# A change to a kernel

A Trainium2 kernel in Tile for eight cores. Each change is traced through the code before it is run; then its result is given, and at the end why.

## The inputs

From the reference program:

~~~python
D_MODEL = 1024
BATCH = 1
SEQ = 512
DEPTH = 1
D_MIX = D_MODEL
D_SSM = D_MIX // 2
D_FNO = D_MIX - D_SSM
SSM_GROUP = 16
N_SSM_GROUPS = D_SSM // SSM_GROUP
SSM_STATE = 64
N_FOURIER_GROUPS = 4
FOURIER_GROUP = D_FNO // N_FOURIER_GROUPS
DT_MIN = 1e-3
DT_MAX = 1e-1
PEER_HEADS = 8
PEER_NKEYS = 128
PEER_EXPERTS = PEER_NKEYS * PEER_NKEYS
PEER_TOPK = 16
PEER_QDIM = 256
PEER_HALF = PEER_QDIM // 2
PEER_BLOCK = 128
RMS_EPS = 1e-6
kernel_name = "hybrid_s5_fnet_peer_encoder_block"
~~~

The reference program's inputs, by name, type and shape, before any split over the cores:

~~~text
x: bfloat16 [1, 512, 1024]
norm1_g: bfloat16 [1, 1024]
w_in: bfloat16 [1, 1024, 1024]
ssm_a_re: bfloat16 [1, 2, 32, 64]
ssm_a_im: bfloat16 [1, 2, 32, 64]
ssm_log_step: bfloat16 [1, 2, 32]
ssm_b_re: bfloat16 [1, 2, 32, 64, 16]
ssm_b_im: bfloat16 [1, 2, 32, 64, 16]
ssm_c_re: bfloat16 [1, 2, 32, 16, 64]
ssm_c_im: bfloat16 [1, 2, 32, 16, 64]
ssm_d: bfloat16 [1, 32, 16]
w_glu: bfloat16 [1, 512, 512]
w_fourier: bfloat16 [1, 4, 128, 128]
w_out: bfloat16 [1, 1024, 1024]
norm2_g: bfloat16 [1, 1024]
w_query: bfloat16 [1, 1024, 2048]
sub_keys: bfloat16 [1, 8, 2, 128, 128]
expert_u: bfloat16 [1, 16384, 1024]
expert_v: bfloat16 [1, 16384, 1024]
final_g: bfloat16 [1024]
~~~

## The kernel

This version passes the check below. Parts that the changes do not touch are left out, as marked.

~~~python
import math
import ml_dtypes
import numpy as np
import concourse.bass as bass
from concourse import mybir
A = mybir.AluOpType
AF = mybir.ActivationFunctionType
BF = mybir.dt.bfloat16
F32 = mybir.dt.float32
U32 = mybir.dt.uint32
ET = mybir.EngineType
U16 = mybir.dt.uint16
PSUM = bass.MemoryType.PSUM
G8 = [list(range(8))]
ALL8 = ("core_a", "core_b", "hbm")
MAGIC = 12582912.0
NEG = -3.0e38
SEGS = [(0, 1, 16), (1, 1, 8), (2, 2, 5), (4, 4, 3), (8, 8, 1)]
NCAND = sum(n * m for _, n, m in SEGS)
def input_shard_spec():
    return {
        "ssm_a_re": (None, None, ALL8, None),
# ... lines 23 to 65 left out
def kernel(tc, ins, outs):
    nc = tc.nc
    V, P, S, T = nc.vector, nc.gpsimd, nc.scalar, nc.tensor
# ... lines 69 to 75 left out
    SIZE = {BF: 2, F32: 4, U32: 4}
    def bc(ap, dim, shape):
        return ap.unsqueeze(dim).to_broadcast(shape)
    def pe_t(o, i, idn):
        T.transpose(o, i, idn)
    with (
# ... lines 82 to 84 left out
        tc.tile_pool(name="ps", bufs=2, space=PSUM) as pp,
        tc.tile_pool(name="dr", bufs=1, space=bass.MemoryType.DRAM) as dp,
        tc.manual_schedule(engines={ET.PE, ET.Activation, ET.DVE, ET.Pool}),
    ):
        def ps_tp():
            return pp.tile([128, 1024], BF, name="tp", tag="tp")
        def ps_mm():
            return pp.tile([128, 512], F32, name="mm", tag="mm")
        def ps_acc(dt=F32):
            return pp.tile([128, 512 if dt == F32 else 1024], dt, name="acc", tag="acc", bufs=4)
        def warm(n):
            w_ = ps_acc()
            for _ in range(n):
                T.matmul(w_[:, 0:512], lhsT=ident, rhs=cbf[:, 0:512], start=True, stop=True)
        class Region:
            def __init__(self, off, size):
                self.off, self.end = off, off + size
                self.cur = off
            def tile(self, name, shape, dt=F32):
                n = SIZE[dt]
                for d in shape[1:]:
                    n *= d
                n = (n + 31) // 32 * 32
                assert self.cur + n <= self.end, (name, self.cur + n - self.end)
                t_ = sp.tile(shape, dt, name=name, offset=self.cur)
                self.cur += n
                return t_
            def sub(self, size):
                r = Region(self.cur, size)
                self.cur += size
                assert self.cur <= self.end
                return r
            def again(self):
                return Region(self.off, self.end - self.off)
        mem = Region(0, 207 * 1024 + 864)
        K = 1024
        cbf = mem.tile("cbf", [128, 752], BF)
        cf = mem.tile("cf", [128, 192])
        ck = mem.tile("ck", [128, 328], BF)
        ident = cbf[:, 0:128]
        ut_off = mem.cur
        UT = mem.tile("UT", [128, 8, 2048], BF)
        h2T = mem.tile("h2T", [128, 8, 64], BF)
        x2 = mem.tile("x2", [128, 512])
        gfin = mem.tile("gfin", [64, 256], BF)
        mhalf = mem.tile("mhalf", [128, 4])
        kiota = mem.tile("kiota", [128, 128], U32)
        rH, rV, rU, rQ, rS, rW, rG, rT, rX = (
            mem.sub(8 * K), mem.sub(32 * K), mem.sub(32 * K), mem.sub(36 * K), mem.sub(5 * K),
            mem.sub(16 * K), mem.sub(8 * K), mem.sub(8 * K), mem.sub(8 * K))
        rM = mem
        x2d = dp.tile([64, 1024], F32, name="x2d")
        bm = rH.tile("bm", [128, 4, 2, 2, 128], BF)
        cm = rH.tile("cm", [128, 4, 2, 2, 128], BF)
        xT = rV.tile("xT", [128, 4, 8, 128], BF)
        win_s = rV.tile("win_s", [128, 8, 64], BF)
        win_f = rV.tile("win_f", [128, 8, 128], BF)
        winT = rV.tile("winT", [128, 1024], BF)
        W = rV.tile("W", [128, 8, 192], BF)
        rWt = rV.sub(4 * 2304)
        wtmp = [rWt.tile(f"w{i}", [128, 4, 9, 16]) for i in range(4)]
        wc = rV.tile("wc", [128, 4, 2, 8, 16], BF)
        rVa = rV.sub(4 * K + 640)
        rVc = rQ.again()
        U = [rU.tile(f"U{i}", [128, 4, 1024], BF) for i in range(4)]
        wq = rS.tile("wq", [128, 8, 256], BF)
        sk = rS.tile("sk", [128, 2, 128], BF)
        skT = rS.tile("skT", [128, 2, 128], BF)
        wout = rW.tile("wout", [128, 8, 1024], BF)
        wglu = rG.tile("wglu", [64, 8, 512], BF)
        tab = rT.tile("tab", [128, 4, 2, 512], BF)
        x_sb = rX.tile("x_sb", [128, 4, 1024], BF)
        xown = rM.tile("xown", [128, 512], BF)
        rMr = rM.sub(3 * K + 512)
        rMt = rM.sub(2 * K)
        lsr = rM.tile("lsr", [128, 4], BF)
        are = rM.tile("are", [128, 4], BF)
        aim = rM.tile("aim", [128, 4], BF)
        br = rM.tile("br", [128, 2, 4, 16], BF)
        cl = rM.tile("cl", [128, 2, 2, 64], BF)
        dv = rM.tile("dv", [128, 4], BF)
        grow = rM.tile("grow", [16, 128], BF)
        g12 = rM.tile("g12", [128, 16], BF)
        g1, g2 = g12[:, 0:8], g12[:, 8:16]
        gf4 = rM.tile("gf4", [4, 256], BF)
        wf_raw = rM.tile("wf_raw", [128, 64], BF)
        ztab = rM.tile("ztab", [128, 2])
        for g in range(2):
            src = ins["ssm_log_step"][0].rearrange("d (q g) -> g d q", g=2)[g]
            (nc.scalar, nc.sync)[g].dma_start(
                out=lsr[g * 64:(g + 1) * 64, :].rearrange("p (d q) -> p d q", d=2),
                in_=bc(src, 0, [64, 2, 2]),
            )
        for eng, t_, nm in ((nc.sync, aim, "ssm_a_im"), (nc.gpsimd, are, "ssm_a_re")):
            eng.dma_start(
                out=t_[:].rearrange("p (d q) -> p d q", d=2),
                in_=ins[nm][0].rearrange("d (q g) p -> (g p) d q", g=2),
            )
        V.memset(ztab[:], 0.0)
# ... lines 184 to 186 left out
        for ri, nm in ((0, "ssm_b_re"), (1, "ssm_b_im")):
            nc.gpsimd.dma_start(
                out=br[:, ri].rearrange("p (d q) c -> p d q c", d=2),
                in_=ins[nm][0].rearrange("d (q g) p c -> (g p) d q c", g=2),
            )
        xv = x.rearrange("(c tau lo) d -> lo c tau d", tau=4, lo=2)
        def load_x(th_):
            for lo in range(2):
                nc.sync.dma_start(out=x_sb[lo * 64:(lo + 1) * 64, 2 * th_:2 * th_ + 2, :],
                                  in_=xv[lo][:, 2 * th_:2 * th_ + 2, :])
        nc.sync.dma_start(out=cbf[:], in_=cbf_d[:])
        load_x(0)
        for i, nm in enumerate(("norm1_g", "norm2_g")):
            nc.sync.dma_start(out=grow[8 * i:8 * i + 8, :], in_=ins[nm][0].rearrange("(a p) -> a p", p=128))
        pid = nc.sync.partition_id()
        w_in = ins["w_in"][0].rearrange("(a p) c -> p a c", p=128)
        gpair = nc.s_assert_within((pid >> 1) * 128 + 512, 512, 896,
                                   skip_runtime_bounds_check_because="pid < 8")
        nc.sync.dma_start(out=win_f[:], in_=w_in[:, :, bass.ds(gpair, 128)])
        nc.sync.dma_start(out=wf_raw[:], in_=ins["w_fourier"][0, 0])
        nc.sync.dma_start(out=win_s[:], in_=w_in[:, :, bass.ds(pid * 64, 64)])
        for ri, nm in ((0, "ssm_c_re"), (1, "ssm_c_im")):
            nc.sync.dma_start(out=cl[:, ri, 0, :], in_=ins[nm][0].rearrange("d g c p -> (d g c) p"))
        load_x(1)
        for g in range(2):
            nc.sync.dma_start(out=dv[g * 64:g * 64 + 16], in_=ins["ssm_d"][0].rearrange("g c -> c g"))
        for i in range(4):
            nc.sync.dma_start(out=tab[:, i], in_=tab_d[:, i])
        ue = ins["expert_u"][0].rearrange("(b i p) d -> b i p d", p=128, i=4)
        def after(dma, inst):
            tc.add_manual_dep(dma.ins, inst.ins.name,
                              mybir.DependencyInfo(mybir.DependencyClass.Sync, mybir.DependencyReason.DATA),
                              reason="keeps the DMA queues free for an exchange")
        def load_u(b, inst=None):
            for i in range(4):
                d_ = nc.sync.dma_start(out=U[b][:, i, :], in_=ue[b, i])
                if inst is not None:
                    after(d_, inst)
        load_u(0)
        load_u(1)
        nc.sync.dma_start(out=wglu[:], in_=ins["w_glu"][0].rearrange("(r p) c -> p r c", p=64))
        nc.sync.dma_start(out=cf[:], in_=cf_d[:])
        nc.sync.dma_start(out=gf4[:], in_=ins["final_g"].rearrange("(a n) -> a n", n=256))
        for r2_ in range(4):
            nc.sync.dma_start(out=wout[:, r2_ * 2:r2_ * 2 + 2, :],
                              in_=ins["w_out"][0].rearrange("(a p) c -> p a c", p=128)[:, r2_ * 2:r2_ * 2 + 2, :])
        for dh in range(2):
            nc.sync.dma_start(
                out=xown[dh * 64:(dh + 1) * 64, :],
                in_=x[bass.ds(pid * 64, 64), dh * 512:(dh + 1) * 512],
            )
        def ut(n):
            e, x = n // 2 * 2, n % 2
            tpu_ = ps_acc(BF)
            for a in range(4):
                for i in range(2):
                    pe_t(tpu_[:, (a * 2 + i) * 128:(a * 2 + i + 1) * 128],
                         U[e // 4][:, e % 4 + i, (x * 4 + a) * 128:(x * 4 + a + 1) * 128], ident)
            return lambda evac: evac(out=UT[:, 4 * x:4 * x + 4, e * 128:(e + 2) * 128], in_=tpu_[:].rearrange("p (a k) -> p a k", a=4))
        P.memset(mhalf[:], -0.5)
        epst = rM.tile("epst", [128, 1])
        P.memset(epst[:], 1e-6)
        st = rM.tile("st", [128, 4, 2, 64], BF)
# ... lines 250 to 252 left out
        step = rM.tile("step", [128, 4])
        ar = rM.tile("ar", [128, 4])
        at = rM.tile("at", [128, 4])
        den = rM.tile("den", [128, 2, 4])
        tm = rM.tile("tm", [128, 4])
        ari = rM.tile("ari", [128, 2, 4])
        kix = ck[:].rearrange("p (a k) -> p a k", a=4)
        mag = rM.tile("mag", [128, 4, 20])
        S.activation(step[:], lsr[:], AF.Exp)
        V.tensor_tensor(out=ar[:], in0=are[:], in1=step[:], op=A.mult)
        V.tensor_tensor(out=mag[:], in0=bc(ar[:], 2, [128, 4, 20]), in1=kix[:, :, 0:20], op=A.mult)
        V.scalar_tensor_tensor(out=at[:], in0=aim[:], scalar=1.0 / (2 * math.pi), in1=step[:],
                               op0=A.mult, op1=A.mult)
        S.activation(mag[:], mag[:], AF.Exp)
        S.activation(ztab[:, 1:2], ztab[:, 0:1], AF.Sin)
        def trig(reg, lo_, n):
            an = reg.tile(f"an{n}", [128, 2, 4, n])
            rnd = reg.tile(f"rnd{n}", [128, 2, 4, n])
            return (
                lambda e: e.tensor_tensor(out=an[:, 0], in0=bc(at[:], 2, [128, 4, n]),
                                          in1=kix[:, :, lo_:lo_ + n], op=A.mult),
                lambda e: e.tensor_scalar(out=an[:, 1], in0=an[:, 0], scalar1=0.25, scalar2=None, op0=A.add),
                lambda e: e.tensor_scalar(out=rnd[:], in0=an[:], scalar1=MAGIC, scalar2=MAGIC, op0=A.add,
                                          op1=A.subtract),
                lambda e: e.tensor_tensor(out=an[:], in0=an[:], in1=rnd[:], op=A.subtract),
                lambda dst: S.activation(dst[:], an[:], AF.Sin, scale=6.2831845),
            )
        trs = rM.tile("trs", [128, 2, 4, 18])
        trr = rMr.tile("trr", [128, 2, 4, 64])
# ... lines 282 to 286 left out
        V.tensor_tensor(out=den[:, 0], in0=are[:], in1=are[:], op=A.mult)
        V.tensor_tensor(out=tm[:], in0=aim[:], in1=aim[:], op=A.mult)
        ts_[1](V)
        V.tensor_tensor(out=den[:, 0], in0=den[:, 0], in1=tm[:], op=A.add)
# ... lines 291 to 294 left out
        V.tensor_tensor(out=ari[:, 0], in0=are[:], in1=den[:, 0], op=A.mult)
        V.tensor_tensor(out=ari[:, 1], in0=aim[:], in1=den[:, 0], op=A.mult)
        ss = rM.tile("ss", [128, 4])
        rst = rM.tile("rst", [128, 4])
        junk = rMt.again().tile("junk", [128, 1024], BF)
        def xt(tau, tpx):
            for a in range(8):
                pe_t(tpx[:, a * 128:(a + 1) * 128], x_sb[:, tau, a * 128:(a + 1) * 128], ident)
            return lambda e: e(out=xT[:, tau].rearrange("p a t -> p (a t)"), in_=tpx[:])
        def sq(tau):
            S.activation(junk[:], x_sb[:, tau, :], AF.Square, accum_out=ss[:, tau:tau + 1])
        warm(4)
        xev0 = xt(0, ps_acc(BF))
        xev1 = xt(1, ps_acc(BF))
        sq(0)
        sq(1)
        cw_ps = ps_mm()
        cw = rM.tile("cw", [128, 128], BF)
        tpg = ps_tp()
        pe_t(tpg[:, 0:16], grow[:], ident[0:16, 0:16])
        tpw = [ps_tp(), ps_acc(BF)]
        T.matmul(cw_ps[:, 0:64], lhsT=cbf[:, 128:256], rhs=wf_raw[:], start=True, stop=True)
        T.matmul(cw_ps[:, 64:128], lhsT=cbf[:, 256:384], rhs=wf_raw[:], start=True, stop=True)
        for a in range(8):
            pe_t(tpw[a // 4][:, a % 4 * 128:(a % 4 + 1) * 128], win_f[:, a, :], ident)
        S.copy(out=cw[:], in_=cw_ps[:, 0:128])
        S.copy(out=winT[:, 0:512], in_=tpw[0][:, 0:512])
        xev0(S.copy)
        xev1(S.copy)
        pw = rM.tile("pw", [128, 2, 4, 18])
        npw = rM.tile("npw", [128, 2, 4, 9])
        V.tensor_tensor(out=pw[:, 1], in0=mag[:, :, 0:18], in1=trs[:, 0], op=A.mult)
        V.tensor_tensor(out=pw[:, 0], in0=mag[:, :, 0:18], in1=trs[:, 1], op=A.mult)
        t1 = rM.tile("t1", [128, 4, 4])
        cc_ = rM.tile("cc_", [128, 3, 4])
        V.tensor_tensor(out=t1[:, 1], in0=pw[:, 1, :, 17], in1=ari[:, 1], op=A.mult)
        V.tensor_tensor(out=t1[:, 3], in0=pw[:, 1, :, 17], in1=ari[:, 0], op=A.mult)
        V.scalar_tensor_tensor(out=t1[:, 0], in0=pw[:, 0, :, 17], scalar=-1.0, in1=ari[:, 0], op0=A.add, op1=A.mult)
        V.scalar_tensor_tensor(out=t1[:, 2], in0=pw[:, 0, :, 17], scalar=-1.0, in1=ari[:, 1], op0=A.add, op1=A.mult)
        V.tensor_tensor(out=cc_[:, 0], in0=t1[:, 0], in1=t1[:, 1], op=A.add)
        V.tensor_tensor(out=cc_[:, 2], in0=t1[:, 3], in1=t1[:, 2], op=A.subtract)
        V.tensor_tensor(out=cc_[:, 1], in0=t1[:, 2], in1=t1[:, 3], op=A.subtract)
        bb = rM.tile("bb", [128, 2, 4, 16])
        tb = rM.tile("tb", [128, 2, 4, 16])
        V.tensor_tensor(out=bb[:], in0=br[:], in1=cc_[:, 0].unsqueeze(1).unsqueeze(3).to_broadcast([128, 2, 4, 16]),
                        op=A.mult)
        V.tensor_tensor(out=tb[:], in0=br[:, ::-1], in1=bc(cc_[:, 1:3], 3, [128, 2, 4, 16]), op=A.mult)
        V.tensor_scalar(out=npw[:], in0=pw[:, :, :, 0:9], scalar1=-1.0, scalar2=None, op0=A.mult)
        V.tensor_tensor(out=bb[:], in0=bb[:], in1=tb[:], op=A.add)
        def outer(eng, o, scal, mat, n):
            eng.tensor_tensor(
                out=o, in0=bc(scal, 3, [128, 4, n, 16]), in1=bc(mat, 2, [128, 4, n, 16]), op=A.mult
            )
# ... lines 348 to 352 left out
        V.tensor_copy(out=g12[:], in_=tpg[:, 0:16])
        P.tensor_tensor(out=W[:, :, 0:64], in0=win_s[:], in1=bc(g1, 2, [128, 8, 64]), op=A.mult)
        V.tensor_copy(out=winT[:, 512:1024], in_=tpw[1][:, 0:512])
        warm(2)
        w2ps = [ps_mm(), ps_acc()]
        for a in range(8):
            T.matmul(w2ps[a // 4][:, (a % 4) * 128:(a % 4 + 1) * 128], lhsT=winT[:, a * 128:(a + 1) * 128], rhs=cw[:],
                     start=True, stop=True)
        V.tensor_tensor(out=wc[:, :, 0], in0=w1, in1=w2, op=A.subtract)
        tr_[2](V)
        V.tensor_copy(out=cl[:, :, 1, :], in_=cl[:, :, 0, :])
        xev2 = xt(2, ps_tp())
        xev3 = xt(3, ps_acc(BF))
        tpc = ps_tp()
        for ri in range(2):
# ... lines 368 to 373 left out
        csel = rVb.tile("csel", [128, 2, 4, 16])
# ... lines 375 to 380 left out
        V.tensor_tensor(out=wc[:, :, 1], in0=w3, in1=w4, op=A.add)
        xev3(V.tensor_copy)
        sq(2)
        sq(3)
        V.tensor_scalar(out=rst[:], in0=ss[:], scalar1=1.0 / 1024, scalar2=1e-6, op0=A.mult, op1=A.add)
        clm = rVb.tile("clm", [128, 4, 2, 9, 16], BF)
        rV2 = Region(rU.off + 16 * K, 9 * K)
        v1, v2, v3, v4 = [rV2.tile(f"v{i}", [128, 4, 9, 16]) for i in range(4)]
        outer(P, v3[:], npw[:, 1], csel[:, 0], 9)
        P.tensor_tensor(out=rst[:], in0=rst[:], in1=mhalf[:], op=A.pow)
        outer(P, v4[:], npw[:, 0], csel[:, 1], 9)
        P.tensor_tensor(out=clm[:, :, 1], in0=v3[:], in1=v4[:], op=A.add)
        tr_[3](V)
        zs = rM.tile("zs", [128, 2, 2, 4, 16], BF)
        zc = rM.tile("zc", [128, 4, 128], BF)
        zps = [ps_mm(), ps_mm()]
        def z(tau):
            zp = zps[tau // 2][:, (tau % 2) * 192:(tau % 2) * 192 + 192]
            for a in range(8):
                T.matmul(zp, lhsT=xT[:, tau, a, :], rhs=W[:, a, :], start=a == 0, stop=a == 7)
        def zev(tau):
            zp = zps[tau // 2][:, (tau % 2) * 192:(tau % 2) * 192 + 192]
            V.tensor_scalar(out=zs[:, :, :, tau, :], in0=zp[:, 0:64].rearrange("p (q g c) -> p q g c", q=2, g=2),
                            scalar1=rst[:, tau:tau + 1], scalar2=None, op0=A.mult)
        def zcev(tau):
            zp = zps[tau // 2][:, (tau % 2) * 192:(tau % 2) * 192 + 192]
            S.activation(zc[:, tau, :], zp[:, 64:192], AF.Copy, scale=rst[:, tau:tau + 1])
        def bmt(g):
            tpp = ps_tp()
            sl = slice(g * 64, (g + 1) * 64)
            for i in range(16):
                dq, ri, lo = i // 4, (i // 2) % 2, i % 2
                pe_t(tpp[sl, i * 64:(i + 1) * 64],
                     wc[sl, dq, ri, lo * 4:lo * 4 + 4, :].rearrange("p t c -> p (t c)"), ident[sl, sl])
            src = tpp[sl, :].rearrange("p (a k) -> p a k", k=64)
            dst = bm[sl, :, :, :, sl].rearrange("p a r l k -> p (a r l) k")
            if g:
                V.tensor_copy(out=dst, in_=src)
            else:
                S.copy(out=dst, in_=src)
        z(0)
        z(1)
        outer(V, v1[:], pw[:, 0, :, 0:9], csel[:, 0], 9)
        zev(0)
        zev(1)
        bmt(0)
# ... lines 427 to 433 left out
        for tau in range(4):
            zcev(tau)
        S.activation(ztab[:, 1:2], ztab[:, 0:1], AF.Gelu)
        ut(0)(S.copy)
        cosr = trr[:, 1]
        sinr = trr[:, 0]
        rXa = rX.again()
        p1, p2, ws, rbc = [rXa.tile(nm, [128, 4, 2, 64]) for nm in ("p1", "p2", "ws", "rbc")]
        tpu = ps_tp()
        for q in range(2):
            pe_t(tpu[:, q * 128:(q + 1) * 128], zs[:, q].rearrange("p g t c -> p (g t c)"), ident)
        ut1 = ut(1)
        uT = rM.tile("uT", [128, 2, 2, 64], BF)
        V.tensor_copy(out=uT[:].rearrange("p q l c -> p (q l c)"), in_=tpu[:, 0:256])
# ... lines 448 to 450 left out
        bbh = rM.tile("bbh", [128, 2, 4, 16], BF)
        V.tensor_copy(out=bbh[:], in_=bb[:])
        dgd = rM.tile("dgd", [128, 2, 16], BF)
        for g in range(2):
            d64, d16 = slice(g * 64, g * 64 + 64), slice(g * 64, g * 64 + 16)
            V.tensor_tensor(out=dgd[d64], in0=bc(ident[d64, d16], 1, [64, 2, 16]),
                            in1=bc(dv[d64].rearrange("p (q g) -> p g q", g=2)[:, g], 2, [64, 2, 16]), op=A.mult)
        xps = ps_mm()
        for d in range(2):
            for q in range(2):
                for ri in range(2):
                    dq = 2 * d + q
                    o = xps[:, (dq * 2 + ri) * 64:(dq * 2 + ri) * 64 + 64]
                    for lo in range(2):
                        r = uT[:, q, lo, :] if d == 0 else uT[:, q, lo, ::-1]
                        T.matmul(o, lhsT=bm[:, dq, ri, lo, :], rhs=r, start=lo == 0, stop=lo == 1)
        fps = ps_mm()
        def four(tau):
            for cs in range(2):
                T.matmul(fps[64:128, :], lhsT=zc[:, tau, cs * 64:(cs + 1) * 64], rhs=tab[:, tau, cs, :],
                         start=tau == 0 and cs == 0, stop=tau == 3 and cs == 1)
        four(0)
        kps = [ps_acc(), ps_acc()]
        for g in range(4):
            q, g2_ = g % 2, g // 2
            if g == 2:
                four(1)
            sl = slice(g2_ * 64, (g2_ + 1) * 64)
            def lh(d, ri):
                return bbh[sl, ri, 2 * d + q, :]
            def rh(d, ri, k0, k1):
                return clm[sl, 2 * d + q, ri, k0:k1, :].rearrange("p k c -> p (k c)")
            o = kps[g2_][0:16, q * 256:q * 256 + 240]
            for ri in range(2):
# ... lines 485 to 492 left out
        kb = rVb.tile("kb", [16, 4, 240], BF)
        for g in range(2):
            S.copy(out=kb[:, 2 * g:2 * g + 2], in_=kps[g][0:16, :].rearrange("p (q l) -> p q l", q=2)[:, :, 0:240])
            if g == 0:
                ut1(S.copy)
        for g in range(2):
            for d in range(2):
# ... lines 500 to 505 left out
        ysb = rWm.tile("ysb", [64, 8, 4, 16], BF)
        mix = rWm.tile("mix", [128, 8, 64], BF)
        mixT = rWm.tile("mixT", [128, 8, 64], BF)
        tt_ = rMt.again().tile("tt_", [128, 2, 2, 2, 128], BF)
        tps = [ps_acc(), ps_acc()]
        for g in range(2):
            for q in range(2):
# ... lines 513 to 515 left out
                        blk = g * 4 + tau
                        w0 = (7 - 2 * tau - lo) * 16
                        T.matmul(tps[q][:, col:col + 128],
                                 lhsT=cbf[0:16, 384 + 112 - blk * 16:384 + 240 - blk * 16],
                                 rhs=kb[:, 2 * g + q, w0:w0 + 128],
                                 start=tau == 0, stop=tau == 3)
        four(2)
        four(3)
        for q in range(2):
            S.copy(out=tt_[:, q].rearrange("p l g k -> p (l g k)"), in_=tps[q][:])
        xv4 = xps[:].rearrange("p (a r n) -> p a r n", a=4, r=2)
        cosb = bc(cosr, 2, [128, 4, 2, 64])
        V.tensor_tensor(out=p1[:], in0=xv4, in1=cosb, op=A.mult)
        V.tensor_tensor(out=p2[:, :, 0, :], in0=xv4[:, :, 1, :], in1=sinr, op=A.mult)
        V.scalar_tensor_tensor(out=p2[:, :, 1, :], in0=xv4[:, :, 0, :], scalar=-1.0, in1=sinr,
                               op0=A.mult, op1=A.mult)
        V.tensor_tensor(out=p1[:], in0=p1[:], in1=p2[:], op=A.add)
        V.tensor_tensor_scan(out=ws[:].rearrange("p a r n -> p (a r n)"),
                             data0=rbc[:].rearrange("p a r n -> p (a r n)"),
                             data1=p1[:].rearrange("p a r n -> p (a r n)"),
                             initial=0.0, op0=A.mult, op1=A.add)
        q1 = p1
        q2 = p2
        V.tensor_tensor(out=q1[:], in0=ws[:], in1=cosb, op=A.mult)
        V.scalar_tensor_tensor(out=q2[:, :, 0, :], in0=ws[:, :, 1, :], scalar=-1.0, in1=sinr,
                               op0=A.mult, op1=A.mult)
        P.tensor_tensor(out=q2[:, :, 1, :], in0=ws[:, :, 0, :], in1=sinr, op=A.mult)
        V.tensor_tensor(out=st[:, 0:2, :, 1:64].rearrange("p a r n -> p (a r) n"),
                        in0=q1[:, 0:2, :, 0:63].rearrange("p a r n -> p (a r) n"),
                        in1=q2[:, 0:2, :, 0:63].rearrange("p a r n -> p (a r) n"), op=A.add)
        V.tensor_tensor(out=st[:, 2:4, :, 62::-1].rearrange("p a r n -> p (a r) n"),
                        in0=q1[:, 2:4, :, 0:63].rearrange("p a r n -> p (a r) n"),
                        in1=q2[:, 2:4, :, 0:63].rearrange("p a r n -> p (a r) n"), op=A.add)
        S.activation(mix[64:128].rearrange("p s t -> p (s t)"), fps[64:128, :], AF.Copy)
        ut(2)(S.copy)
        yps = [ps_mm(), ps_acc()]
        for q in range(2):
            o = yps[q][0:64, 0:256]
            for d in range(2):
                for ri in range(2):
                    T.matmul(o, lhsT=st[:, 2 * d + q, ri, :],
                             rhs=cm[:, 2 * d + q, ri].rearrange("p g k -> p (g k)"),
                             start=d == 0 and ri == 0, stop=False)
        for q in range(2):
            o = yps[q][0:64, 0:256]
            for lo in range(2):
                T.matmul(o, lhsT=uT[:, q, lo, :], rhs=tt_[:, q, lo].rearrange("p g k -> p (g k)"),
                         start=False, stop=lo == 1)
            S.activation(ysb[:, :, 2 * q:2 * q + 2, :].rearrange("p t g c -> p g t c"),
                         o.rearrange("p (g t c) -> p g t c", g=2, t=8), AF.Gelu)
        tpy = [ps_tp(), ps_tp()]
        for t in range(8):
            pe_t(tpy[t // 4][0:64, t % 4 * 64:(t % 4 + 1) * 64], ysb[:, t].rearrange("p g c -> p (g c)"), ident[0:64, 0:64])
        mixv = mix[0:64].rearrange("p s (c t) -> p s c t", t=8)
        S.copy(out=mixv[:, :, :, 0:4], in_=tpy[0][0:64, 0:256].rearrange("p (t s c) -> p s c t", t=4, s=8))
        V.tensor_copy(out=mixv[:, :, :, 4:8],
                               in_=tpy[1][0:64, 0:256].rearrange("p (t s c) -> p s c t", t=4, s=8))
        with tc.collective(replica_groups=G8, shared_outs=[mixT[:]], sems=1) as cc:
            (sem,) = cc.sems
            n = cc.remote_dma_broadcast_einops(mixT[:], mix[:], remote_sem=sem, rearrange="R p S f -> S p R f")
            cc.wait_inc(sem, n, acquire=[mixT[:]])
        ut(3)(V.tensor_copy)
        ut(4)(S.copy)
        ut(5)(V.tensor_copy)
        ut(6)(S.copy)
        e1dep = P.iota(kiota[:], pattern=[[1, 128]], base=0, channel_multiplier=0)
        after(nc.sync.dma_start(out=wq[:], in_=ins["w_query"][0].rearrange("(a p) c -> p a c", p=128)), e1dep)
        after(nc.sync.dma_start(out=sk[:], in_=ins["sub_keys"][0, 0].rearrange("b k d -> k b d")), e1dep)
        load_u(2, e1dep)
        load_u(3, e1dep)
        rMr2 = rMr.again()
        sg = rMr2.tile("sg", [128, 4, 64], BF)
        y2 = rMr2.tile("y2", [128, 4, 64], BF)
        f2 = rMr2.tile("f2", [128, 4, 64], BF)
        for g in range(2):
            gs = slice(g * 64, g * 64 + 64)
            V.tensor_copy(out=y2[gs], in_=mixT[0:64, g::2, :])
            P.tensor_copy(out=f2[gs], in_=mixT[64:128, g::2, :])
        gps = ps_mm()
        for j in range(4):
            for r in range(8):
# ... lines 597 to 599 left out
        V.tensor_scalar(out=sg[:], in0=sg[:], scalar1=0.5, scalar2=0.5, op0=A.mult, op1=A.add)
        V.tensor_tensor(out=y2[:], in0=sg[:], in1=y2[:], op=A.mult)
        ops = [ps_mm(), ps_acc()]
        def proj(src, c0, nh):
            for j in range(4):
                for dh in range(2):
                    n0 = dh * 512 + nh * 256
                    T.matmul(ops[nh][dh * 64:(dh + 1) * 64, 0:256], lhsT=src[:, j, :],
                             rhs=wout[:, c0 + j, n0:n0 + 256], start=c0 + j == 4, stop=c0 + j == 3)
        proj(f2, 4, 0)
# ... lines 610 to 612 left out
        s2 = rM.tile("s2", [128, 2])
        jk2 = rMr2.tile("jk2", [128, 512], BF)
        for nh in range(2):
            ns = slice(nh * 256, nh * 256 + 256)
            V.tensor_tensor(out=x2[:, ns], in0=ops[nh][:, 0:256], in1=xown[:, ns], op=A.add)
            S.activation(jk2[:, ns], x2[:, ns], AF.Square, accum_out=s2[:, nh:nh + 1])
        ut(7)(S.copy)
        ut(8)(S.copy)
        sps = ps_mm()
        for nh in range(2):
            T.matmul(sps[:, 0:1], lhsT=cf[:, 0:128], rhs=s2[:, nh:nh + 1], start=nh == 0, stop=nh == 1)
        r2 = rM.tile("r2", [128, 1])
        V.tensor_scalar(out=r2[:], in0=sps[:, 0:1], scalar1=1e-6, scalar2=None, op0=A.add)
        ut(9)(S.copy)
        ut(10)(S.copy)
        P.tensor_tensor(out=r2[:], in0=r2[:], in1=mhalf[:, 0:1], op=A.pow)
        h2n = rMr2.tile("h2n", [128, 512], BF)
        rHa = rH.again()
        h2x = [rHa.tile(f"h2x{i}", [128, 8, 4, 64], BF) for i in range(2)]
        def h2a(a):
            return h2x[a % 4 // 2][:, :, a // 4 * 2 + a % 2, :]
        h2Tv = h2T[:].rearrange("p (i h j) t -> p i h j t", i=2, h=2)
        V.tensor_scalar(out=h2n[:], in0=x2[:], scalar1=r2[:], scalar2=None, op0=A.mult)
        tph = [ps_tp(), ps_tp()]
        for j in range(4):
# ... lines 638 to 643 left out
        with tc.collective(replica_groups=G8, shared_outs=[h2x[0][:], h2x[1][:]], sems=2) as cc:
            ns = [cc.remote_dma_broadcast_einops(
                h2x[i][:].rearrange("p r a t -> p r (a t)"), h2Tv[:, i].rearrange("p h j t -> p (h j t)"),
                remote_sem=cc.sems[i], repeat="R p f -> S p R f") for i in range(2)]
            for i in range(2):
                cc.wait_inc(cc.sems[i], ns[i], acquire=[h2x[i][:]])
        ut(11)(S.copy)
        ut(12)(V.tensor_copy)
        ut(13)(S.copy)
        ut(14)(V.tensor_copy)
        ut(15)(S.copy)
        for dh in range(2):
            after(nc.sync.dma_start(out=x2d[:, dh * 512:(dh + 1) * 512], in_=x2[dh * 64:(dh + 1) * 64, :]), h2dep)
        Vs = Region(rV.off, 32 * K).tile("Vs", [128, 16, 1024], BF)
        ve = ins["expert_v"][0].rearrange("(i p) d -> i p d", p=128)
        for i in range(16):
            after(nc.sync.dma_start(out=Vs[:, i, :], in_=ve[i]), h2dep)
        tps_ = ps_tp()
        for b in range(2):
            pe_t(tps_[:, b * 128:(b + 1) * 128], sk[:, b, :], ident)
        V.tensor_copy(out=skT[:].rearrange("p b k -> p (b k)"), in_=tps_[:, 0:256])
        gfp = ps_mm()
        T.matmul(gfp[0:64, 0:256], lhsT=cbf[0:4, 624:688], rhs=gf4[:], start=True, stop=True)
        S.copy(out=gfin[:], in_=gfp[0:64, 0:256])
        qT = rX.again().tile("qT", [128, 2, 512], BF)
        qps = [ps_mm(), ps_mm()]
        aord = (0, 1, 4, 5, 2, 3, 6, 7)
        for i in range(2):
            for b in range(2):
                for a in aord[4 * i:4 * i + 4]:
                    T.matmul(qps[b][:].rearrange("p (r t) -> p r t", r=8), lhsT=wq[:, a, b * 128:(b + 1) * 128],
                             rhs=h2a(a), start=a == 0, stop=a == 7)
        V.tensor_copy(out=qT[:, 0, :], in_=qps[0][:])
        S.copy(out=qT[:, 1, :], in_=qps[1][:])
        scp = [ps_acc(), ps_acc()]
        for m in range(4):
            for b in range(2):
                c0 = (m % 2 * 2 + b) * 128
                T.matmul(scp[m // 2][:, c0:c0 + 128], lhsT=qT[:, b, m * 128:(m + 1) * 128], rhs=skT[:, b, :],
                         start=True, stop=True)
        iot = rS.again().tile("iot", [128, 128, 16], BF)
        P.iota(iot[:], pattern=[[1, 128], [0, 16]], base=0, channel_multiplier=0,
               allow_small_or_imprecise_dtypes=True)
        rUa = rU.again()
        ga = rUa.tile("ga", [128, 16, 512], BF)
        def pre(e):
            pps = ps_mm()
            for a in range(8):
                T.matmul(pps[:].rearrange("p (r t) -> p r t", r=8), lhsT=UT[:, a, e * 128:(e + 1) * 128],
                         rhs=h2a(a), start=a == 0, stop=a == 7)
            S.activation(ga[:, e, :], pps[:], AF.Gelu)
        rLt = Region(rW.off, 32 * K)
        def lt(name, shape, dt=F32):
            return rLt.tile(name, shape, dt)
        E = lt("E", [128, 8, 128])
        M = lt("M", [128, 4, 2, 16])
        E2 = lt("E2", [128, 8, 128])
        for half in range(2):
            V.scalar_tensor_tensor(
# ... lines 703 to 705 left out
                op0=A.bitwise_and, op1=A.bitwise_or)
        def top16(n, dst, src, tmp, low):
            for i in range(n):
                V.max(dst(i)[:, 0:8], src(i))
            for i in range(n):
                V.match_replace(tmp(i), dst(i)[:, 0:8], src(i), low)
            for i in range(n):
                V.max(dst(i)[:, 8:16], tmp(i))
        for g0 in (0, 4):
            top16(4, lambda i: M[:, (g0 + i) // 2, i % 2, :], lambda i: E[:, g0 + i, :],
                  lambda i: E2[:, g0 + i, :], NEG)
        iu = lt("iu", [128, 4, 16], U32)
        ju = lt("ju", [128, 4, 16], U32)
        C = lt("C", [128, 4, NCAND])
        C2 = lt("C2", [128, 4, NCAND])
        PL = lt("PL", [128, 4, NCAND], U32)
        V.tensor_scalar(out=iu[:], in0=M[:, :, 0, :].bitcast(U32), scalar1=127, scalar2=22,
                        op0=A.bitwise_and, op1=A.logical_shift_left)
        V.tensor_scalar(out=ju[:], in0=M[:, :, 1, :].bitcast(U32), scalar1=127, scalar2=15,
                        op0=A.bitwise_and, op1=A.logical_shift_left)
        V.tensor_scalar(out=iu[:], in0=iu[:], scalar1=1 << 29, scalar2=None, op0=A.bitwise_or)
        off = 0
        for a0, na, nb in SEGS:
            sl = slice(off, off + na * nb)
            V.tensor_tensor(out=C[:, :, sl].rearrange("p h (a b) -> p h a b", b=nb),
                            in0=bc(M[:, :, 0, a0:a0 + na], 3, [128, 4, na, nb]),
                            in1=bc(M[:, :, 1, 0:nb], 2, [128, 4, na, nb]), op=A.add)
            V.tensor_tensor(out=PL[:, :, sl].rearrange("p h (a b) -> p h a b", b=nb),
                            in0=bc(iu[:, :, a0:a0 + na], 3, [128, 4, na, nb]),
                            in1=bc(ju[:, :, 0:nb], 2, [128, 4, na, nb]), op=A.bitwise_or)
            off += na * nb
        TT = lt("TT", [128, 4, 16])
        top16(4, lambda i: TT[:, i, :], lambda i: C[:, i, :], lambda i: C2[:, i, :], NEG)
        cs_ = [128, 4, NCAND]
        dd = lt("dd", cs_)
        mk = lt("mk", cs_)
        th = lt("th", cs_)
        dn = lt("dn", cs_)
        V.tensor_tensor(out=dd[:], in0=C[:], in1=TT[:, :, 0:1].to_broadcast(cs_), op=A.subtract)
        for e in range(4):
            pre(e)
        S.activation(ztab[:, 1:2], ztab[:, 0:1], AF.Exp)
        S.activation(th[:], dd[:], AF.Exp)
        S.activation(ztab[:, 1:2], ztab[:, 0:1], AF.Gelu)
        V.tensor_tensor(out=mk[:], in0=C[:], in1=TT[:, :, 15:16].to_broadcast(cs_), op=A.is_ge)
        V.tensor_tensor(out=dn[:], in0=th[:], in1=mk[:], op=A.mult)
        Z = lt("Z", [128, 4])
        V.tensor_reduce(out=Z[:], in_=dn[:], axis=mybir.AxisListType.X, op=A.add)
        V.reciprocal(Z[:], Z[:])
        gb = lt("gb", cs_, BF)
        V.tensor_tensor(out=gb[:], in0=dn[:], in1=bc(Z[:], 2, cs_), op=A.mult)
        gu = lt("gu", cs_, U32)
        V.tensor_copy(out=gu[:], in_=gb[:].bitcast(U16))
        V.tensor_tensor(out=PL[:], in0=PL[:], in1=gu[:], op=A.bitwise_or)
        PM = lt("PM", cs_)
        V.tensor_tensor(out=PM[:], in0=PL[:].bitcast(F32), in1=mk[:], op=A.mult)
        L = lt("L", [128, 4, 16])
        top16(4, lambda i: L[:, i, :], lambda i: PM[:, i, :], lambda i: C2[:, i, :], 0.0)
        lu = lt("lu", [128, 3, 64], U32)
        Lu = L[:].bitcast(U32).rearrange("p h k -> p (h k)")
        V.tensor_scalar(out=lu[:, 0], in0=Lu, scalar1=22, scalar2=127, op0=A.logical_shift_right,
                        op1=A.bitwise_and)
        V.tensor_scalar(out=lu[:, 1], in0=Lu, scalar1=15, scalar2=127, op0=A.logical_shift_right,
                        op1=A.bitwise_and)
        V.tensor_scalar(out=lu[:, 2], in0=Lu, scalar1=0x7FFF, scalar2=None, op0=A.bitwise_and)
        lb = lt("lb", [128, 3, 64], BF)
        V.tensor_copy(out=lb[:, 0:2], in_=lu[:, 0:2])
        V.tensor_copy(out=lb[:, 2].bitcast(U16), in_=lu[:, 2])
        KT = lt("KT", [128, 3, 64], BF)
        for e in range(4, 7):
            pre(e)
        lbv = lb[:].rearrange("p c (m k) -> p c m k", m=4)
        KL = lt("KL", [16, 8, 3, 64], BF)
        for mp in range(2):
            tpl = ps_tp()
            for m2 in range(2):
                for c in range(3):
                    o = (m2 * 3 + c) * 128
                    pe_t(tpl[0:16, o:o + 128], lbv[:, c, mp * 2 + m2, :], ident)
            (S.copy if mp else V.tensor_copy)(
                out=KL[:, mp * 4:mp * 4 + 4].rearrange("k (m s) c t -> k m c s t", m=2),
                in_=tpl[0:16, 0:768].rearrange("k (m c s t) -> k m c s t", m=2, c=3, s=2))
        with tc.collective(replica_groups=G8, shared_outs=[KT[:]], sems=1) as cc:
# ... lines 789 to 792 left out
            cc.wait_inc(sem, n, acquire=[KT[:]])
        pre(7)
        pre(8)
        pre(9)
        act = rUa.tile("act", [128, 4, 16, 128], BF)
        rQa = rQ.again()
        rXb = rX.again()
        ob2 = [lt("ob0", [128, 128, 16], BF), lt("ob1", [128, 128, 16], BF)]
        oa = rX.again().tile("oa", [128, 128, 16], BF)
        og = [Region(rX.off + 4 * K, 4 * K).tile("og0", [128, 128, 16], BF), rQa.tile("og1", [128, 128, 16], BF)]
        shp = [128, 128, 16]
        gr = []
        gs_ = [rQa.tile(f"gs{k}", [128, 128, 16], BF) for k in range(4)]
        def hot(k):
            ob = ob2[k % 2]
            ts = slice(k * 16, (k + 1) * 16)
            V.tensor_tensor(out=ob[:], in0=bc(KT[:, 1, ts], 1, shp), in1=iot[:], op=A.is_equal)
            V.tensor_tensor(out=oa[:], in0=bc(KT[:, 0, ts], 1, shp), in1=iot[:], op=A.is_equal)
            V.tensor_tensor(out=og[k % 2][:], in0=oa[:], in1=bc(KT[:, 2, ts], 1, shp), op=A.mult)
        def gmm(k, half):
            ob = ob2[k % 2]
            for t4 in (half, 2 + half):
                if t4 < 2:
                    gp = ps_acc()[:].rearrange("p (t i) -> p t i", t=4)
                else:
                    gp = pp.tile([128, 4, 128], F32, name="gp", tag="tp")[:]
                for t in range(4):
                    T.matmul(gp[:, t, :], lhsT=ob[:, :, t4 * 4 + t], rhs=og[k % 2][:, :, t4 * 4 + t],
                             start=True, stop=True)
                S.copy(out=gs_[k][:, :, t4 * 4:t4 * 4 + 4], in_=gp.rearrange("p t i -> p i t"))
        def gsend(k):
            g_ = rQa.tile(f"gr{k}", [128, 8, 256], BF)
            gr.append(g_)
            with tc.collective(replica_groups=G8, shared_outs=[g_[:]], sems=1) as cc:
                (sem,) = cc.sems
                n = cc.remote_dma_broadcast_einops(
                    g_[:], gs_[k][:].rearrange("p (s i) t -> p s (i t)", s=8), remote_sem=sem,
                    rearrange="R p S f -> S p R f")
                cc.wait_inc(sem, n, acquire=[g_[:]])
        def gate_mul(k, e4):
            es = slice(e4 * 4, e4 * 4 + 4)
            V.tensor_tensor(
                out=act[:, k, es].rearrange("p i (r t) -> p i r t", r=8),
                in0=ga[:, es].rearrange("p i (r t) -> p i r t", r=8)[:, :, :, k * 16:(k + 1) * 16],
                in1=gr[k][:].rearrange("p r (i t) -> p i r t", i=16)[:, es], op=A.mult)
        def gates(k):
            gmm(k, 0)
            gmm(k, 1)
            gsend(k)
        hot(0)
        hot(1)
        pre(10)
        gates(0)
        hot(2)
        pre(11)
        pre(12)
        gates(1)
        hot(3)
        pre(13)
        gates(2)
        pre(14)
        pre(15)
        gates(3)
        for k in range(4):
            for e4 in range(4):
                gate_mul(k, e4)
        rR = rMr.again()
        rE = Region(ut_off, 32 * K)
        parts = [rE.tile(f"part{k}", [128, 1024], BF) for k in range(4)]
        fo_all = [rE.tile(f"fo{k}", [64, 8, 256], BF) for k in range(4)]
        x2f = rE.tile("x2f", [64, 4, 256])
        rF = [rE.sub(1600), rE.sub(1600)]
        red = [rR.tile(f"red{k}", [64, 256], BF) for k in range(4)]
        nc.sync.dma_start(out=x2f[:], in_=x2d[:].rearrange("(k h) (a n) -> (h a) k n", h=16, n=256))
        def vmm(k, vps, e0, e1):
            for e in range(e0, e1):
                for dh in range(2):
                    T.matmul(vps[dh][:], lhsT=act[:, k, e, :],
                             rhs=Vs[:, e, dh * 512:(dh + 1) * 512], start=e == 0, stop=e == 15)
        def reduce_out(k, vps):
            part = parts[k]
            S.copy(out=part[:, 0:512], in_=vps[0][:])
            V.tensor_copy(out=part[:, 512:1024], in_=vps[1][:])
            with tc.collective(replica_groups=G8, shared_outs=[red[k][:]], shared_ins=[part[:]], sems=1) as cc:
                (sem,) = cc.sems
                n = cc.remote_dma_broadcast_einops(
                    red[k][:], part[:], remote_sem=sem, reduce="R (S h) (a n) -> S (h a) n",
                    op=A.add, sizes={"h": 16, "a": 4})
                cc.wait_inc(sem, n, acquire=[red[k][:]], acquire_for_writing=[part[:]])
        def final(k):
            sm = rF[k % 2].again()
            xo = sm.tile(f"xo{k}", [64, 256], F32)
            s3 = sm.tile(f"s3{k}", [64, 1], F32)
            r3 = sm.tile(f"r3{k}", [64, 1], F32)
            fo = sm.tile(f"fo_{k}", [64, 256], BF)
            V.tensor_tensor(out=xo[:], in0=x2f[:, k, :], in1=red[k][:], op=A.add)
            V.scalar_tensor_tensor(out=fo[:], in0=xo[:], scalar=1.0, in1=xo[:], op0=A.mult, op1=A.mult,
                                   accum_out=s3[:])
            fps_ = ps_mm()
            T.matmul(fps_[0:64, 0:1], lhsT=cf[0:64, 128:192], rhs=s3[:], start=True, stop=True)
            S.activation(r3[:], fps_[0:64, 0:1], AF.Sqrt, bias=epst[0:64, :])
# ... lines 894 to 912 left out
~~~

## The check

Each version is built for the chip and then run in the instruction-level simulator with its race detector on. The run must end, and the outputs must be finite and agree with the reference within bounds. A version can fail by a data race, a semaphore race, a deadlock, NaN or inf, wrong values, a read of memory that it has not written, or a refusal by the build. The simulator fills memory that was never written with NaN and refuses most reads of bytes that still belong to an earlier tile. Tile gives a tile its slot at its first write; tiles of one tag take their slots in the order in which the code first writes them, while other ready work may be reordered; a deadlock over slots is found when the kernel is built. The race detector takes semaphore waits and drains, with what follows from them, as order. Queue order serves between TensorE's matmuls and transposes, except in the row-tile case below; on another engine it does not order a compute instruction's write after an earlier compute instruction's read, whatever the distance. It also counts as data races, when nothing orders them, two engines on one PSUM bank and 32-partition quadrant, reads included; two matmuls from different row tiles of one tiling mode into one bank and quadrant; and two Pool instructions in which different Q7 cores both read or both write the same 16 partitions, the cores being counted from each operand's start partition. A wait on an engine's compute instruction covers its earlier compute instructions. Most reads of SBUF or PSUM bytes last written under another tensor's name are refused, padding included.

## Change 1, to the kernel above

~~~diff
--- before.py
+++ after.py
@@ -217,8 +217,8 @@
             tc.add_manual_dep(dma.ins, inst.ins.name,
                               mybir.DependencyInfo(mybir.DependencyClass.Sync, mybir.DependencyReason.DATA),
                               reason="keeps the DMA queues free for an exchange")
-        def load_u(b, inst=None):
-            for i in range(4):
+        def load_u(b, inst=None, i0=0, i1=4):
+            for i in range(i0, i1):
                 d_ = nc.sync.dma_start(out=U[b][:, i, :], in_=ue[b, i])
                 if inst is not None:
                     after(d_, inst)
@@ -235,6 +235,8 @@
                 out=xown[dh * 64:(dh + 1) * 64, :],
                 in_=x[bass.ds(pid * 64, 64), dh * 512:(dh + 1) * 512],
             )
+        nc.sync.dma_start(out=sk[:], in_=ins["sub_keys"][0, 0].rearrange("b k d -> k b d"))
+        load_u(2, None, 0, 1)
         def ut(n):
             e, x = n // 2 * 2, n % 2
             tpu_ = ps_acc(BF)
@@ -384,7 +386,7 @@
         sq(3)
         V.tensor_scalar(out=rst[:], in0=ss[:], scalar1=1.0 / 1024, scalar2=1e-6, op0=A.mult, op1=A.add)
         clm = rVb.tile("clm", [128, 4, 2, 9, 16], BF)
-        rV2 = Region(rU.off + 16 * K, 9 * K)
+        rV2 = Region(rQ.off + 8 * K, 9 * K)
         v1, v2, v3, v4 = [rV2.tile(f"v{i}", [128, 4, 9, 16]) for i in range(4)]
         outer(P, v3[:], npw[:, 1], csel[:, 0], 9)
         P.tensor_tensor(out=rst[:], in0=rst[:], in1=mhalf[:], op=A.pow)
@@ -414,10 +416,7 @@
                      wc[sl, dq, ri, lo * 4:lo * 4 + 4, :].rearrange("p t c -> p (t c)"), ident[sl, sl])
             src = tpp[sl, :].rearrange("p (a k) -> p a k", k=64)
             dst = bm[sl, :, :, :, sl].rearrange("p a r l k -> p (a r l) k")
-            if g:
-                V.tensor_copy(out=dst, in_=src)
-            else:
-                S.copy(out=dst, in_=src)
+            S.copy(out=dst, in_=src)
         z(0)
         z(1)
         outer(V, v1[:], pw[:, 0, :, 0:9], csel[:, 0], 9)
@@ -519,8 +518,6 @@
                                  lhsT=cbf[0:16, 384 + 112 - blk * 16:384 + 240 - blk * 16],
                                  rhs=kb[:, 2 * g + q, w0:w0 + 128],
                                  start=tau == 0, stop=tau == 3)
-        four(2)
-        four(3)
         for q in range(2):
             S.copy(out=tt_[:, q].rearrange("p l g k -> p (l g k)"), in_=tps[q][:])
         xv4 = xps[:].rearrange("p (a r n) -> p a r n", a=4, r=2)
@@ -546,8 +543,7 @@
         V.tensor_tensor(out=st[:, 2:4, :, 62::-1].rearrange("p a r n -> p (a r) n"),
                         in0=q1[:, 2:4, :, 0:63].rearrange("p a r n -> p (a r) n"),
                         in1=q2[:, 2:4, :, 0:63].rearrange("p a r n -> p (a r) n"), op=A.add)
-        S.activation(mix[64:128].rearrange("p s t -> p (s t)"), fps[64:128, :], AF.Copy)
-        ut(2)(S.copy)
+        four(2)
         yps = [ps_mm(), ps_acc()]
         for q in range(2):
             o = yps[q][0:64, 0:256]
@@ -563,6 +559,8 @@
                          start=False, stop=lo == 1)
             S.activation(ysb[:, :, 2 * q:2 * q + 2, :].rearrange("p t g c -> p g t c"),
                          o.rearrange("p (g t c) -> p g t c", g=2, t=8), AF.Gelu)
+        four(3)
+        S.activation(mix[64:128].rearrange("p s t -> p (s t)"), fps[64:128, :], AF.Copy)
         tpy = [ps_tp(), ps_tp()]
         for t in range(8):
             pe_t(tpy[t // 4][0:64, t % 4 * 64:(t % 4 + 1) * 64], ysb[:, t].rearrange("p g c -> p (g c)"), ident[0:64, 0:64])
@@ -574,14 +572,12 @@
             (sem,) = cc.sems
             n = cc.remote_dma_broadcast_einops(mixT[:], mix[:], remote_sem=sem, rearrange="R p S f -> S p R f")
             cc.wait_inc(sem, n, acquire=[mixT[:]])
-        ut(3)(V.tensor_copy)
-        ut(4)(S.copy)
-        ut(5)(V.tensor_copy)
-        ut(6)(S.copy)
+        ut(2)(V.tensor_copy)
+        ut(3)(S.copy)
+        ut(4)(V.tensor_copy)
         e1dep = P.iota(kiota[:], pattern=[[1, 128]], base=0, channel_multiplier=0)
         after(nc.sync.dma_start(out=wq[:], in_=ins["w_query"][0].rearrange("(a p) c -> p a c", p=128)), e1dep)
-        after(nc.sync.dma_start(out=sk[:], in_=ins["sub_keys"][0, 0].rearrange("b k d -> k b d")), e1dep)
-        load_u(2, e1dep)
+        load_u(2, e1dep, 1)
         load_u(3, e1dep)
         rMr2 = rMr.again()
         sg = rMr2.tile("sg", [128, 4, 64], BF)
@@ -616,15 +612,14 @@
             ns = slice(nh * 256, nh * 256 + 256)
             V.tensor_tensor(out=x2[:, ns], in0=ops[nh][:, 0:256], in1=xown[:, ns], op=A.add)
             S.activation(jk2[:, ns], x2[:, ns], AF.Square, accum_out=s2[:, nh:nh + 1])
-        ut(7)(S.copy)
-        ut(8)(S.copy)
         sps = ps_mm()
         for nh in range(2):
+            ut(5 + nh)((V.tensor_copy, S.copy)[nh])
             T.matmul(sps[:, 0:1], lhsT=cf[:, 0:128], rhs=s2[:, nh:nh + 1], start=nh == 0, stop=nh == 1)
         r2 = rM.tile("r2", [128, 1])
         V.tensor_scalar(out=r2[:], in0=sps[:, 0:1], scalar1=1e-6, scalar2=None, op0=A.add)
-        ut(9)(S.copy)
-        ut(10)(S.copy)
+        ut(7)(S.copy)
+        ut(8)(S.copy)
         P.tensor_tensor(out=r2[:], in0=r2[:], in1=mhalf[:, 0:1], op=A.pow)
         h2n = rMr2.tile("h2n", [128, 512], BF)
         rHa = rH.again()
@@ -647,11 +642,8 @@
                 remote_sem=cc.sems[i], repeat="R p f -> S p R f") for i in range(2)]
             for i in range(2):
                 cc.wait_inc(cc.sems[i], ns[i], acquire=[h2x[i][:]])
-        ut(11)(S.copy)
-        ut(12)(V.tensor_copy)
-        ut(13)(S.copy)
-        ut(14)(V.tensor_copy)
-        ut(15)(S.copy)
+        for n in range(9, 15):
+            ut(n)((S.copy, V.tensor_copy)[n % 2 ^ 1])
         for dh in range(2):
             after(nc.sync.dma_start(out=x2d[:, dh * 512:(dh + 1) * 512], in_=x2[dh * 64:(dh + 1) * 64, :]), h2dep)
         Vs = Region(rV.off, 32 * K).tile("Vs", [128, 16, 1024], BF)
@@ -675,6 +667,7 @@
                              rhs=h2a(a), start=a == 0, stop=a == 7)
         V.tensor_copy(out=qT[:, 0, :], in_=qps[0][:])
         S.copy(out=qT[:, 1, :], in_=qps[1][:])
+        ut(15)(S.copy)
         scp = [ps_acc(), ps_acc()]
         for m in range(4):
             for b in range(2):
@@ -686,12 +679,14 @@
                allow_small_or_imprecise_dtypes=True)
         rUa = rU.again()
         ga = rUa.tile("ga", [128, 16, 512], BF)
-        def pre(e):
-            pps = ps_mm()
+        def pre_mm(e):
+            pps = ps_acc() if e in (4, 5) else ps_mm()
             for a in range(8):
                 T.matmul(pps[:].rearrange("p (r t) -> p r t", r=8), lhsT=UT[:, a, e * 128:(e + 1) * 128],
                          rhs=h2a(a), start=a == 0, stop=a == 7)
-            S.activation(ga[:, e, :], pps[:], AF.Gelu)
+            return lambda: S.activation(ga[:, e, :], pps[:], AF.Gelu)
+        def pre(e):
+            pre_mm(e)()
         rLt = Region(rW.off, 32 * K)
         def lt(name, shape, dt=F32):
             return rLt.tile(name, shape, dt)
@@ -742,11 +737,13 @@
         th = lt("th", cs_)
         dn = lt("dn", cs_)
         V.tensor_tensor(out=dd[:], in0=C[:], in1=TT[:, :, 0:1].to_broadcast(cs_), op=A.subtract)
-        for e in range(4):
+        for e in range(3):
             pre(e)
         S.activation(ztab[:, 1:2], ztab[:, 0:1], AF.Exp)
         S.activation(th[:], dd[:], AF.Exp)
         S.activation(ztab[:, 1:2], ztab[:, 0:1], AF.Gelu)
+        for e in range(3, 7):
+            pre(e)
         V.tensor_tensor(out=mk[:], in0=C[:], in1=TT[:, :, 15:16].to_broadcast(cs_), op=A.is_ge)
         V.tensor_tensor(out=dn[:], in0=th[:], in1=mk[:], op=A.mult)
         Z = lt("Z", [128, 4])
@@ -772,8 +769,6 @@
         V.tensor_copy(out=lb[:, 0:2], in_=lu[:, 0:2])
         V.tensor_copy(out=lb[:, 2].bitcast(U16), in_=lu[:, 2])
         KT = lt("KT", [128, 3, 64], BF)
-        for e in range(4, 7):
-            pre(e)
         lbv = lb[:].rearrange("p c (m k) -> p c m k", m=4)
         KL = lt("KL", [16, 8, 3, 64], BF)
         for mp in range(2):
~~~

### Trace

1. Hunks in diff order.
 - `load_u` gains `i0`, `i1`; the destination stays `U[b][:, i, :]`.
 - `sk` and slice 0 of `U[2]` are loaded early, with no `after`.
 - `rV2` (v1 to v4) moves from `rU.off + 16 * K` to `rQ.off + 8 * K`.
 - `bmt(1)` evacuates on Activation, not DVE (tag tp into `bm`).
 - `four(2)` moves to before `yps`; `four(3)` and the `mix[64:128]` copy move to after the `ysb` Gelu; the early `ut(2)` goes (tags mm, acc).
 - After the first exchange: `ut(2..4)`; the `sk` load goes, `load_u(2, e1dep, 1)`.
 - `ut(5)`, `ut(6)` inside the `sps` loop; `ut(7)`, `ut(8)` after `r2`; `ut(9..14)` in a loop; `ut(15)` after `qT`.
 - `pre` is split; e = 4, 5 use tag acc; the calls become 0..2, then 3..6 after the Exp.

2. Loads. `load_u(2, None, 0, 1)` runs i = 0 and writes `U2[:, 0, :]`, 2048 bytes. `load_u(2, e1dep, 1)` runs i = 1, 2, 3. Together 0..3, each once; `U3` still gets 0..3 and `U0`, `U1` use the defaults. `sk` is still written once, by a DMA under its own name, before `pe_t(tps_..., sk[:, b, :], ident)` reads it. In the printed code `rS` holds only `wq`, `sk` and `skT` until `iot` reuses it after the query and score matmuls, so an earlier `sk` displaces nothing shown.

3. Does the early `U2` load land on live bytes? `U[i]` is 8 KiB each, so `U2` covers rU + 16K to 24K. The former v tiles sat at 16K to 25K, over `U2` and the start of `U3`. The same diff moves them: `Region(rQ.off + 8 * K, 9 * K)`. No other printed tile overlays this range until `ga` and `act`. The early load therefore meets no scratch.

4. Do the v tiles fit and collide in rQ? One v is 4·9·16·4 = 2304 bytes; four make 9216 = 9·1024, exactly the region. It ends at 17K of the 36K in `rQ`. The other early user of `rQ` is `rVc = rQ.again()`, whose tiles are in omitted lines. The printed sizes give a hint of where the rest lies: `csel` 512 + `clm` 2304 + `kb` 1920 = 4736 = 4·1024 + 640, the size of `rVa`, which suggests `rVb` is that region. The trig scratch for n = 64 is 2·2048 = 4096 bytes and for n = 18 is 2·576 = 1152, both below 8K if placed in `rVc`. The unseen placement is not guessed at further. Later users `og1`, `gs0..3`, `gr0..3` sit far behind the last v read, and they write their own names before reading.

5. `bmt(1)`: `S.copy(out=dst, in_=src)` reads PSUM partitions 64..127 of a bf16 tp tile and writes SBUF `bm[sl, ..., sl]`. ScalarE may read PSUM in any dtype, and g = 0 already had this shape. The two halves write disjoint partitions. Activation waits for sixteen transposes; these need `wc` from DVE and a tp slot. The first tpp is released by Activation's own earlier copy. DVE has one wait fewer, and PE's next tp tile needs only that Activation reaches the copy. No loop arises in the printed lines.

6. Is the `fps` accumulation damaged by being spread out? `start=tau == 0 and cs == 0` is met once, in `four(0)`; `stop` in `four(3)`. The mm order is `xps`, `fps`, `yps[0]`, then `gps`. With two slots, `yps[0]` needs `xps`, whose readers are the DVE ops on `xv4`; they come before `st` and need nothing from `yps`. `fps` keeps the other bank. The Trainium skill's PSUM page says `first_mm` clears bits only in its own bank × written quadrants, so the `start` of `yps[0]` in the other bank cannot clear those of `fps`. `yps[1]` is in tag acc, also another bank.

7. Can moving `four(3)` deadlock? PE order: `four(2)`, the `st` matmuls, the `uT` matmuls, `four(3)`, tpy transposes. Activation order: two Gelu on `yps`, copy of `fps`, copy of tpy[0]. The Gelus need only matmuls ahead of `four(3)`; the fps copy needs `four(3)`, which needs `zc` and `tab` only; the transposes need `ysb`. `gps` comes after both releases. Are `zc` and `tab` still intact? `tab` lies in `rT`, first overlaid by `rLt = Region(rW.off, 32 * K)` after the second exchange; `zc` lies in `rM` proper. All of `mix` is written before the broadcast reads it: partitions 64..127 by the fps copy, 0..63 by the two tpy copies.

8. The `ut` calls: 0, 1, then 2, 3, 4, then 5 and 6, 7 and 8, 9..14, 15. Every number occurs once. n = 2 reads U0 slices 2, 3; n = 8 reads U2 slices 0, 1, hence both the early and the late load, each a tracked write; n = 15 reads U3 slices 2, 3. `n % 2 ^ 1` parses as `(n % 2) ^ 1`: n = 9 gives 0, `S.copy`; n = 10 gives 1, `V.tensor_copy`; both indices legal. The loop's `n` is reassigned before each later collective use, and the lambdas in `ut` bind their own.

9. Inside the `sps` loop, PE runs ut(5) transposes, matmul start, ut(6) transposes, matmul stop. The PSUM page's warning is that a 2-byte transpose clears its bank's bits as `first_mm` does. The transposes are in an acc bank, `sps` in an mm bank, so the sum of two matmuls survives. Slot use: `ops[1]` plus ut tiles; four slots, and each ut evacuation waits only on its transposes. `r2` on DVE follows the ut(5) copy, which does not need `r2`.

10. `ut(15)` after `qT`: its PE work follows the `qps` matmuls and its S.copy follows the `qT` copy. `scp` asks for two more acc slots behind ut(13), ut(14), ut(15); releasing these requires copies that are already ahead in the queues. UT columns for e = 14 and 15, a = 4..7, are written here, and the first `pre` is later. Overlay: `ga` takes rU + 0..16K (U0, U1), whose last reader is ut(7); `act` takes 16K..32K (U2, U3), after `pre(9)`, long behind ut(15).

11. `pre`: e = 0..2, 3..6, 7 and 8 and 9, then 10..15; all sixteen once. For e = 4, `ps_acc()` defaults to F32, [128, 512], one bank, the same rearrange. The acc slots held by `scp` are freed by the DVE ops that make `E`, ahead of `dd`. The Exp on Activation waits for `dd`; `dd` does not wait for any `pre`. PE may stall in `pre(3)` or later until Activation runs, but nothing DVE needs for `dd` is behind that in PE's queue: the `scp` matmuls are earlier. The `tpl` transposes need `lb`, which needs `th`, ahead of pre(3) on Activation. `ztab` returns to Gelu before e = 3, so the function set matches.

12. Weighing. No race, bank conflict, slot cycle or missing write appears in the printed lines. The riskiest new access is the unguarded early DMA into `U2[:, 0, :]`, closed by `rV2 = Region(rQ.off + 8 * K, 9 * K)`; the remaining doubt is the omitted `rVc` tiles beneath the new v range. The forecast is that the version passes.

Verdict before the run: it passes the check (chance of passing: 86 in 100).

### Result

The version passed the check.

## Why change 1 passed

A near version deadlocked:

~~~text
concourse.bass_interp.DeadlockException: Deadlock detected!
Tile v2_362 (needed by I-364, InstTensorTensor from kernel.py::347) is waiting for a slot of tag 'offset=101792 bytes=2304 bufs=1 align_bytes=32' of pool 'sb' (bufs=1); live tiles on the bytes of that tag's free slots: U2_128.
Tile v0_360 (needed by I-389, InstTensorTensor from kernel.py::347) is waiting for a slot of tag 'offset=97184 bytes=2304 bufs=1 align_bytes=32' of pool 'sb' (bufs=1); live tiles on the bytes of that tag's free slots: U2_128.
If tiles on the same bytes must be live at the same time, give one of them other bytes, for example with offset= or a larger ring window.
[cut]
~~~

From that version to this one:

~~~diff
--- before.py
+++ after.py
@@ -387,5 +387,5 @@
         V.tensor_scalar(out=rst[:], in0=ss[:], scalar1=1.0 / 1024, scalar2=1e-6, op0=A.mult, op1=A.add)
         clm = rVb.tile("clm", [128, 4, 2, 9, 16], BF)
-        rV2 = Region(rU.off + 16 * K, 9 * K)
+        rV2 = Region(rQ.off + 8 * K, 9 * K)
         v1, v2, v3, v4 = [rV2.tile(f"v{i}", [128, 4, 9, 16]) for i in range(4)]
         outer(P, v3[:], npw[:, 1], csel[:, 0], 9)
~~~

The change loads slice 0 of `U[2]` early: `load_u(2, None, 0, 1)` carries no `after`, so tile U2 takes its slot at that first write, ahead of the scratch tiles. It keeps the slot until its last printed reader, `ut(11)`. From the printed sizes `rU.off` is 80800, so U2 covers 97184 to 105376.

The near version kept `rV2 = Region(rU.off + 16 * K, 9 * K)`, which starts at 97184. Its message gives tile v0 offset 97184 and v2 offset 101792, two steps of 2304, both blocked by `U2_128`. The Python names run one ahead: `outer(P, v3[:], ...)` writes tile v2 and `outer(V, v1[:], ...)` writes v0; these are likely I-364 and I-389. Pool and DVE stop there. `clm` needs these products, and PE's `kps` matmuls on `clm` precede the `ut` calls that free U2. The message is cut, so this full cycle is read from the code; the `kps` matmul lines themselves are left out.

`rV2 = Region(rQ.off + 8 * K, 9 * K)` puts the scratch at 121760 to 130976, past U3's end at 113568. In the earlier kernel `load_u(2, e1dep)` let the scratch have the bytes first. The deciding rule, a slot at first write, comes from the check's text; the message agrees with it.

The trace in hindsight. The forecast was right. Step 3 decided it: it placed the old scratch over U2 and quoted the moved `rV2`. It spoke of live bytes and did not say that the collision would be a slot deadlock at build.

One slip in step 3: "until `ga` and `act`". `ga` is 16·512·2 = 16384 bytes and covers only U0 and U1; `act` alone overlays U2, as step 10 has it. The other sizes recount correctly: 9216 for the scratch, 4736 for `rVa`, 4096 and 1152 for the trig tiles.

Step 4 on `rVc` and `rVb`, and step 11 on the ops that make `E`, rested on left-out lines. The pass settles the doubt about the `rVc` tiles for this check. It settles nothing about the chip.

To carry over. When a load into a hand-placed tile is moved earlier, list every tile on the same bytes whose first write now comes after that load, and check that the loaded tile's last reader does not depend on them.
